# A change to a kernel

A Trainium2 kernel in Tile. Each change is traced through the code before it is run; then its result is given, and at the end why.

## The inputs

From the reference program:

~~~python
D_MODEL = 1024
BATCH = 1
SEQ = 256
DEPTH = 1
CHUNK = 64
D_SSM = D_MODEL // 2
SSM_GROUP = 16
N_GROUPS = D_SSM // SSM_GROUP
STATE = 64
N_HEADS = 8
HEAD_DIM = 64
D_ATTN = N_HEADS * HEAD_DIM
D_IN = D_SSM + 3 * D_ATTN
D_FF = 4 * D_MODEL
Q_BLOCK = 128
EPS = 1e-6
DT_MIN = 1e-3
DT_MAX = 1e-1
DEPTH_2 = 2
CONF_WIDTH = 512
CONF_KERNEL = 31
SC_WIDTH = 512
SC_KERNEL = 3
MLA_HEADS = 8
QK_NOPE = 64
QK_ROPE = 32
V_HEAD = 64
Q_LORA = 384
KV_LORA = 256
MLA_WIDTH = MLA_HEADS * V_HEAD
ROPE_THETA = 10000.0
N_BRANCH = 3
LN_EPS = 1e-5
RMS_EPS = 1e-6
DEEPNORM_ALPHA = (2 * DEPTH_2) ** 0.25
DEEPNORM_BETA = (8 * DEPTH_2) ** -0.25
ADA_SCALE = 0.5
IN_SIZES = (2 * CONF_WIDTH, CONF_WIDTH, 3 * SC_WIDTH, SC_WIDTH, Q_LORA, KV_LORA, QK_ROPE, MLA_WIDTH, N_BRANCH * D_MODEL)
D_IN_2 = 2 * CONF_WIDTH + CONF_WIDTH + 3 * SC_WIDTH + SC_WIDTH + Q_LORA + KV_LORA + QK_ROPE + MLA_WIDTH + N_BRANCH * D_MODEL
_drawn_inputs = setup_inputs
def setup_inputs(seed=0):
    out = dict(first_inputs(seed))
    for name, value in second_inputs(seed + 1).items():
        if name != "x":
            out[name + "_2"] = value
    return out
def setup_inputs(seed=0):
    import zlib
    import numpy as np
    out = dict(_drawn_inputs(seed))
    spreads = {}
    factors = {'norm_mix': 5.242,
     'A_re': 200.0,
     'A_im': 3.214,
     'log_dt': 3.423,
     'B_re': 4.565,
     'B_im': 4.572,
     'C_re': 4.59,
     'C_im': 4.588,
     'b_glu': 8.0,
     'b_gate': 8.0,
     'norm_mlp': 3.313,
     'norm_final': 2.754,
     'b_ada_2': 8.0,
     'conv_a_w_2': 3.494,
     'conv_a_b_2': 8.0,
     'ln_a_g_2': 8.0,
     'ln_a_b_2': 8.0,
     'w_a_out_2': 3.21,
     'q_norm_g_2': 8.0,
     'kv_norm_g_2': 8.0,
     'w_uq_2': 8.0,
     'w_ukv_2': 4.176,
     'w_c_out_2': 4.274}
    for name, (base, spread) in spreads.items():
        noise = np.random.default_rng([zlib.crc32(name.encode()), seed]).standard_normal(out[name].shape)
        drawn = base * np.exp(spread * noise) if base else spread * noise
        out[name] = __import__('jax').numpy.asarray(drawn.astype(out[name].dtype))
    for name, factor in factors.items():
        out[name] = (out[name] * factor).astype(out[name].dtype)
    return out
~~~

## The kernel

This version passes the check below. Parts that the changes do not touch are left out, as marked.

~~~python
import math
from contextlib import ExitStack, nullcontext
import numpy as np
import concourse.bass as bass
import concourse.tile as tile
from concourse import mybir
F32 = mybir.dt.float32
F32R = mybir.dt.float32r
I32 = mybir.dt.int32
AF = mybir.ActivationFunctionType
ALU = mybir.AluOpType
PSUM = bass.MemoryType.PSUM
ADD, SUB, MUL, MAX, MIN = ALU.add, ALU.subtract, ALU.mult, ALU.max, ALU.min
P = 128
T = 256
D = 1024
KT = 8
MAGIC = 1.5 * 2.0**23
BIG = -1.0e30
EPS = 1e-6
LN_EPS = 1e-5
ALPHA = 4.0**0.25
TWO_PI = 2.0 * math.pi
# ... lines 24 to 29 stand in the diff
def _wblk(w, c0, c1, k0=0, k1=None):
    k1 = w.shape[0] if k1 is None else k1
    b = w[k0:k1, c0:c1].reshape((k1 - k0) // P, P, c1 - c0)
    return b.transpose(1, 0, 2).reshape(P, -1)
class Pack:
    def __init__(self):
        self.parts, self.at, self.n = [], {}, 0
    def add(self, name, a):
        a = np.asarray(a)
        a = a.reshape(P, -1)
        self.at[name] = (self.n, a.shape[1])
        self.n += a.shape[1]
        self.parts.append(a)
    def array(self):
        return np.ascontiguousarray(np.concatenate(self.parts, axis=1))
def layout(inp):
    g = {k: np.asarray(v) for k, v in inp.items()}
    arrays = {}
    x = g["x"][0]
    arrays["xT"] = np.ascontiguousarray(x.T.reshape(KT, P, T).transpose(1, 0, 2))
    def ssm(a):
        return a.reshape(16, 2 * 64).T
# ... lines 52 to 54 left out
    p1.add("log_dt", ssm(np.broadcast_to(g["log_dt"][0][:, None], (32, 64))))
    p1.add("norm_mix", _cols(g["norm_mix"][0]))
    p1.add("iota", np.broadcast_to(np.arange(64, dtype=np.float32), (P, 64)))
    p1.add("c", _cols(g["c_2"][0]))
    p2, pb = Pack(), Pack()
    for n in ("B_re", "B_im"):
        pb.add(n, g[n][0].reshape(16, P, 16).transpose(1, 0, 2))
    for n in ("C_re", "C_im"):
        pb.add(n, g[n][0].transpose(0, 2, 1).reshape(16, P, 16).transpose(1, 0, 2))
    pb.add("D", _cols(g["D_skip"][0]))
    p2.add("ident", np.eye(P, dtype=np.float32))
    pb.add("ident32", np.tile(np.eye(32, dtype=np.float32), (4, 1)))
    q = np.arange(P)[:, None]
    s = np.arange(T)[None, :]
    m05 = np.concatenate([(s[:, :P] < q), (s < q + P)], axis=1).astype(np.float32) * np.float32(0.5)
    pb.add("m05", m05)
    big = np.where(s - P <= q, 0.0, BIG).astype(np.float32)
    p2.add("big", big)
    d1 = np.zeros((P, 386), np.float32)
# ... lines 74 to 76 left out
    perm = np.zeros((P, P), np.float32)
# ... lines 78 to 91 left out
    for l in range(NLAYER):
        p3.add(f"b_ada{l}", _cols(g["b_ada_2"][l]))
        p3.add(f"caw{l}", g["conv_a_w_2"][l].reshape(31, 4, P).transpose(2, 1, 0))
# ... lines 95 to 97 left out
        p3.add(f"cbw{l}", g["conv_b_w_2"][l].reshape(3, 4, P).transpose(2, 1, 0))
        p3.add(f"qng{l}", _cols(g["q_norm_g_2"][l]))
        p3.add(f"kvg{l}", _cols(g["kv_norm_g_2"][l]))
        p3.add(f"lng{l}", _cols(g["ln_g_2"][l]))
        p3.add(f"lnb{l}", _cols(g["ln_b_2"][l]))
    packs = {"p1": p1, "pb": pb, "p2": p2, "p3": p3}
    for k, p in packs.items():
        arrays[k] = p.array()
    arrays["pos"] = np.ascontiguousarray(g["positions_2"])
    chunks = []
    def put(kind, kt, cols, a):
        assert a.shape == (P, kt * cols), (kind, a.shape, kt, cols)
        chunks.append((kind, kt, cols, a))
    def colblk(kind, w, c0, c1, n=128):
        for c in range(c0, c1, n):
            put(kind, w.shape[0] // P, n, _wblk(w, c, c + n))
    w_in = g["w_in"][0]
    colblk("u", w_in, 0, 512)
    colblk("k", w_in, 1024, 1536)
    colblk("q", w_in, 512, 1024)
    for k in range(4):
        put("v", 2, 512, _wblk(w_in, 1536, 2048, 256 * k, 256 * k + 256))
    colblk("gate", g["w_gate"][0], 0, 2048)
    colblk("glu", g["w_glu"][0], 0, 512, 256)
    for i in range(4):
        for n, k in (("w_up_attn", "upa"), ("w_up_ssm", "ups")):
            put(k, 4, 256, _wblk(g[n][0], 256 * i, 256 * i + 256))
    colblk("wout", g["w_out"][0], 0, 1024)
    ada = []
    for l in range(NLAYER):
        wa = g["w_ada_2"][l]
        ada.append([("ada%d" % l, 1, 1024, _wblk(wa, 1024 * r, 1024 * r + 1024, P * k, P * k + P))
                    for r in range(3) for k in range(KT)])
    for i in range(32):
        put("ff1", 8, 128, _wblk(g["w_ff1"][0], 128 * i, 128 * i + 128))
        if i % 2:
            chunks.append(ada[0][i // 2])
    w = g["w_ff2"][0]
    for c in range(8):
        for k in range(4):
            put("ff2", 8, 128, _wblk(w, 128 * c, 128 * c + 128, 1024 * k, 1024 * k + 1024))
            if k < 3 and 3 * c + k < 16:
                chunks.append(ada[1][3 * c + k])
    for l in range(NLAYER):
        w = g["w_in_2"][l]
        colblk("a2", w, 512, 1024)
        at = len(chunks) - 1
        chunks[at:at] = ada[l][16:]
        colblk("a1", w, 0, 512)
        lat = np.concatenate([w[:, 3584:4224]] + [w[:, 4224:4256]] * 4, axis=1)
        colblk("lat", lat, 0, 768)
        colblk("cg", w, 4256, 4768)
        wq = g["w_uq_2"][l].reshape(384, 8, 96)
        wq = np.concatenate([wq[:, :, :64].reshape(384, 512), wq[:, :, 64:].reshape(384, 256)], axis=1)
        colblk("uq", wq, 0, 768, 256)
        wkv = g["w_ukv_2"][l].reshape(256, 8, 128)
        wkv = np.concatenate([wkv[:, :, :64].reshape(256, 512), wkv[:, :, 64:].reshape(256, 512)], axis=1)
        colblk("ukv", wkv, 0, 1024, 512)
        colblk("xb", w, 1536, 2048)
        colblk("gc", w, 2560, 3072)
        colblk("gb", w, 2048, 2560)
        colblk("bg", w, 3072, 3584)
        colblk("ag", w, 1024, 1536)
        for i in range(24):
            put("ml", 8, 128, _wblk(w, 4768 + 128 * i, 4896 + 128 * i))
# ... lines 163 to 175 stand in the diff
        self.nc, self.w, self.meta = nc, w, meta
        self.raw_pool = es.enter_context(tc.tile_pool(name="wraw", bufs=nraw))
        self.h_pool = es.enter_context(tc.tile_pool(name="wh", bufs=nsplit))
        self.l_pool = es.enter_context(tc.tile_pool(name="wl", bufs=nsplit))
        self.nraw, self.nsplit, self.nada, self.ada_pool = nraw, nsplit, 0, None
        self.raw, self.hl = {}, {}
        self.n_dma = self.n_split = self.n_used = 0
    def load_to(self, n, half=None):
        if half == 1:
            t, src, F = self.first
            self.nc.sync.dma_start(t[:, F // 2:], src[:, F // 2:])
            return
        while self.n_dma < min(n, len(self.meta)):
            i = self.n_dma
            kind, kt, cols, off = self.meta[i]
            F = kt * cols
            pool, tag = (self.ada_pool, "ada") if self.is_ada(i) else (self.raw_pool, "raw")
            t = pool.tile([P, F], F32, name=f"raw{i}", tag=tag)
            src = self.w[off:off + P * F].rearrange("(p f) -> p f", p=P)
            if half == 0:
                self.first = t, src, F
                self.nc.sync.dma_start(t[:, :F // 2], src[:, :F // 2])
            else:
                self.nc.sync.dma_start(t, src)
            self.raw[i] = t
            self.n_dma += 1
    def split_to(self, n):
        while self.n_split < min(n, len(self.meta)):
            i = self.n_split
            kind, kt, cols, _ = self.meta[i]
            self.n_split += 1
            if self.is_ada(i):
                continue
# ... lines 209 to 216 stand in the diff
                self.nc.scalar.copy(h[:, s], raw[:, s])
                self.nc.vector.tensor_tensor(l[:, s], raw[:, s], h[:, s].bitcast(F32), SUB)
            self.hl[i] = (h, l)
    def take(self, kind):
        i = self.n_used
        k, kt, cols, _ = self.meta[i]
        assert k == kind, (i, k, kind)
        self.n_used += 1
        self.split_to(i + 1)
        h, l = self.hl.pop(i)
        r = lambda t: t.rearrange("p (k c) -> p k c", k=kt)
        return r(h), r(l)
    def take_raw(self, kind):
        i = self.n_used
        assert self.meta[i][0] == kind, (i, self.meta[i], kind)
        self.n_used += 1
        self.load_to(i + 1)
        return self.raw.pop(i)
    def ahead(self):
        n, j, cnt = len(self.meta), self.n_used, 0
        while j < n and cnt < self.nsplit - 1:
            cnt += not self.is_ada(j)
            j += 1
        self.split_to(j)
        j, raw, ada = self.n_used, 0, 0
        while j < n:
            if self.is_ada(j):
                ada += 1
            elif j >= self.n_split:
                raw += 1
            if raw > self.nraw or ada > self.nada:
                break
            j += 1
        self.load_to(j)
    def is_ada(self, i):
        return self.meta[i][0].startswith("ada")
def program(nc, tc, aps, at, meta, out, dbg=None):
    with ExitStack() as es:
        _program(nc, tc, es, aps, at, meta, out, dbg or {})
def _program(nc, tc, es, aps, at, meta, out, dbg):
    V, A, G, PE = nc.vector, nc.scalar, nc.gpsimd, nc.tensor
    mm, act = PE.matmul, A.activation
    tt, ts, stt = V.tensor_tensor, V.tensor_scalar, V.scalar_tensor_tensor
    scan = V.tensor_tensor_scan
    const = es.enter_context(tc.tile_pool(name="const", bufs=1))
    hlp = es.enter_context(tc.tile_pool(name="hl", bufs=1))
    res = es.enter_context(tc.tile_pool(name="res", bufs=1))
    small = es.enter_context(tc.tile_pool(name="small", bufs=2))
# ... lines 265 to 271 left out
    def nm(s):
        uid[0] += 1
        return f"{s}_{uid[0]}"
    def debug(name, ap):
        if name in dbg:
            nc.sync.dma_start(dbg[name], ap)
# ... lines 278 to 289 left out
    W = Weights(nc, tc, es, aps["w"], meta)
# ... lines 291 to 298 left out
    b1 = b1s.enter_context(tc.tile_pool(name="b1", bufs=1))
# ... lines 300 to 310 left out
    ident = par("ident")
    tasks, deferred = [], []
# ... lines 313 to 315 left out
    def queued(i):
        return tc.issue_after(i.ins) if i is not None else nullcontext()
    def behind():
        return tc.issue_after(tail[-1]) if tail else nullcontext()
    def tick():
# ... lines 321 to 327 left out
        for t in list(tasks):
            if next(t, StopIteration) is StopIteration:
                tasks.remove(t)
    def drain(gen=None):
        while (gen in tasks) if gen is not None else (tasks or deferred):
            tick()
    def mm3(ps, h, l, xh, xl, first, last):
        mm(ps, h, xh, start=first, stop=False)
        mm(ps, h, xl, start=False, stop=False)
        i = mm(ps, l, xh, start=False, stop=last)
        if last:
            tail[:] = [i.ins]
    def hl_tiles(n, tag, pool=hlp):
        return (pool.tile([P, n, T], F32R, name=nm("H"), tag="H" + tag),
                pool.tile([P, n, T], F32R, name=nm("L"), tag="L" + tag))
    def mmtile():
        return pmm.tile([P, 2, T], F32, name=nm("mm"), tag="mm")
    def trtile():
        return ptr.tile([P, 512], F32, name=nm("tr"), tag="tr")
    def sctile():
        return psc.tile([P, 512], F32, name=nm("sc"), tag="sc")
    def sttile():
        return pst.tile([P, 512], F32, name=nm("st"), tag="st")
    def kth(x, k):
        return x[k] if isinstance(x, list) else x[:, k, :]
    def proj(kind, xh, xl, evac):
        ps = mmtile()
        ntile = 0
        while ntile < 2:
            h, l = W.take(kind)
            n = h.shape[1]
            for c in range(h.shape[2] // P):
                s = slice(c * P, c * P + P)
                for k in range(n):
                    mm3(ps[:, ntile, :], h[:, k, s], l[:, k, s], kth(xh, k), kth(xl, k), k == 0, k == n - 1)
                ntile += 1
            W.ahead()
            if ntile == 2:
# ... lines 366 to 380 stand in the diff
        return small.tile([P, n], F32, name=nm(name), tag=f"col{name}{n}")
    def stat_mm(ps, src, k, n):
        nj = min(4, n)
        j = k % nj
        mm(ps[32 * j:32 * j + 32, :src.free_size()], ones[:, :32], src, start=k < nj, stop=k + nj >= n)
    def stat_rows(ps, parts, more=None):
        w = max(o for _, o in parts) + T
        sb = one.tile([P, 512], F32, name=nm("stsb"), tag="stsb")
        r = max(r for r, _ in parts)
        if len({r for r, _ in parts}) == 1:
            A.copy(sb[:r, :w], ps[:r, :w])
        else:
            for r, o in parts:
                A.copy(sb[:r, o:o + T], ps[:r, o:o + T])
        nar = trtile()
        i = 0
        for r, o in parts:
            for q in range(2):
                mm(nar[:, i:i + 1], sb[:r, o + q * P:o + q * P + P], ones32[:r, :], start=True, stop=not more)
                if more:
                    mm(nar[:, i:i + 1], more[o // T][:, q * P:q * P + P], ones[:, 0:1], start=False, stop=True)
# ... lines 402 to 404 left out
    def bcast(cols):
        bs = []
        for i, c in enumerate(cols):
            b = one.tile([P, P], F32, name=nm("bc"), tag=f"bc{i}")
            if i % 2:
                act(b, ones, AF.Copy, scale=c)
            else:
                bc_last[:] = [ts(b, ones, c, None, MUL)]
            bs.append(b)
        ps = trtile()
        for i, b in enumerate(bs):
            mm(ps[:, i * P:i * P + P], b, ident, start=True, stop=True)
        return ps
    def split_scaled(h, l, src, sc):
        act(h, src, AF.Copy, scale=sc)
        stt(l, src, sc, h.bitcast(F32), MUL, SUB)
# ... lines 421 to 474 left out
        for _ in range(8):
# ... lines 476 to 526 left out
        act(nsin, nsin, AF.Sin, scale=-w)
        act(cosT, cosT, AF.Sin, bias=halfpi, scale=-w)
# ... lines 529 to 562 left out
    def s5_pe_tables(q):
        Z, H, KT = Zs[q % 2], Hs[q % 2], KTs[q % 2]
# ... lines 565 to 570 left out
        ps = sctile()
# ... lines 572 to 575 left out
        kv = ps[:, 0:P].rearrange("p (n c) -> p n c", n=4)
# ... lines 577 to 590 left out
    def mix_stats():
        for p in range(2):
            sqs = []
            for q in (2 * p, 2 * p + 1):
                sq = small.tile([P, 2, T], F32, name=nm("sq"), tag="sq")
# ... lines 596 to 607 left out
        ps = bcast([rn[:, 0:1], rn[:, 1:2]])
        A.copy(Rm, ps[:, :T])
    mix = mix_stats()
    for _ in mix:
        pass
    for _ in s5_numbers():
# ... lines 614 to 628 left out
    for _ in range(2):
# ... lines 630 to 670 left out
    def attn1():
        st = {}
        def scores(h):
# ... lines 674 to 677 left out
            be = b1w.tile([P, 384], F32, name=nm("be"), tag="abe")
            act(be, ps[:, 0:384], AF.Tanh, scale=1.0 / 16)
            F = Fb[h % 2]
# ... lines 681 to 696 left out
        def av(h):
# ... lines 698 to 706 left out
            if h % 2:
                i = h // 2
                yah.append(b1.tile([P, T], F32R, name=f"yah{i}", tag=f"kT{i}"))
                yal.append(b1.tile([P, T], F32R, name=f"yal{i}", tag=f"qT{i}"))
# ... lines 711 to 723 left out
    def s5_run():
        sh = [P, 2, 4, 64]
        for q in range(4):
# ... lines 727 to 733 left out
            H, KT = Hs[q % 2], KTs[q % 2]
# ... lines 735 to 794 left out
    drain(at1)
    drain(s5g)
# ... lines 797 to 811 left out
    for _ in range(2):
        proj("glu", gh, gl, evac_glu)
    debug("ys", ysh.bitcast(F32))
    mh, ml = hl_tiles(KT, "8")
# ... lines 816 to 819 left out
        def ev_a(ps, t=t, i=i):
            stt(t, gth[:, 8 + 2 * i:10 + 2 * i, :], 1.0, ps, ADD, MUL)
        def ev_s(ps, t=t, t2=t2, s=s):
# ... lines 823 to 829 left out
    W.nada = NADA
    W.ada_pool = es.enter_context(tc.tile_pool(name="wada", bufs=NADA))
    ms = ExitStack()
    mp = ms.enter_context(tc.tile_pool(name="mlp", bufs=1))
    mw = ms.enter_context(tc.tile_pool(name="mlpw", bufs=2))
# ... lines 835 to 841 left out
    def sqtile(sqst, src, k):
        sq = mw.tile([P, T], F32, name=nm("sq1"), tag="sq1")
        i = act(sq, src, AF.Square)
        if k < KT - 1:
            defer(lambda: stat_mm(sqst, sq, k, KT - 1))
        return sq, i
    def square_later(sqst, src, i):
        sq = small.tile([P, 2, T], F32, name=nm("sq"), tag="sq")
        act(sq, src, AF.Square)
        def later():
            for c in range(2):
                stat_mm(sqst, sq[:, c, :], 2 * i + c, KT)
        defer(later)
    def evac_out(ps):
        i = cnt_o[0]
        cnt_o[0] += 1
        s = slice(2 * i, 2 * i + 2)
# ... lines 859 to 862 left out
    for _ in range(4):
        proj("wout", mh, ml, evac_out)
    debug("h1", h1)
    load_pack(const, "p3")
    def mlp_stats():
        yield
        yield
        nar = stat_rows(sqs, [(P, 0)])
        ts(ms1, nar[:, 0:2], 1.0 / D, EPS, MUL, ADD)
        yield
        ps = bcast([ms1[:, 0:1], ms1[:, 1:2]])
        for i in range(4):
            s = slice(2 * i, 2 * i + 2)
            tt(h1[:, s, :], h1[:, s, :], ps[:, :T].unsqueeze(1).broadcast_to([P, 2, T]), MUL)
    ada = [const.tile([P, 24], F32, name=f"ada{l}") for l in range(NLAYER)]
    crep = const.tile([P, KT, 32], F32, name="crep")
    ca = small.tile([P, KT], F32, name="cact", tag="cact")
    act(ca, par("c"), AF.Tanh, scale=0.5)
    stt(ca, ca, 1.0, par("c"), ADD, MUL)
    ts(ca, ca, 0.5, None, MUL)
    V.tensor_copy(crep, ca.unsqueeze(2).broadcast_to([P, KT, 32]))
    ada_st = {}
    def ada_done(l, r, ps):
        sb = one.tile([P, T], F32, name=nm("adasb"), tag="adasb")
        A.copy(sb, ps)
        def later():
            tp = trtile()
            for b in range(2):
                PE.transpose(tp[:, b * P:b * P + P], sb[:, b * P:b * P + P], ident)
            v = lambda ap: ap[:, 8 * r:8 * r + 8].rearrange("p (j b) -> p b j", b=2)
            tt(v(ada[l]), tp[:, :T].rearrange("p (b j s) -> p b j s", b=2, s=32)[:, :, :, 0],
               v(par(f"b_ada{l}")), ADD)
        defer(later)
    def ada_step(l, i):
        r, k = divmod(i, KT)
        raw = W.take_raw(f"ada{l}")
        if k == 0:
            ada_st["ps"] = pada.tile([P, T], F32, name=nm("ada"), tag="ada")
        ps = ada_st["ps"]
        for j in range(4):
            mm(ps[32 * j:32 * j + 32, :], crep[:, k, :], raw[:, T * j:T * j + T], start=k == 0, stop=k == KT - 1)
        if k == KT - 1:
            ada_done(l, r, ps)
    def ada_step_v(l, i):
        r, k = divmod(i, KT)
        raw = W.take_raw(f"ada{l}")
        if k == 0:
            ada_st["acc"] = mw.tile([P, D], F32, name=nm("adaacc"), tag="adaacc", bufs=1)
        acc = ada_st["acc"]
        if k == 0:
            ts(acc, raw, ca[:, k:k + 1], None, MUL)
        else:
            stt(acc, raw, ca[:, k:k + 1], acc, MUL, ADD)
        if k == KT - 1:
            def later():
                ps = pada.tile([P, T], F32, name=nm("ada"), tag="ada")
                for j in range(4):
                    mm(ps[32 * j:32 * j + 32, :], ones[:, :32], acc[:, T * j:T * j + T], start=True, stop=True)
# ... lines 921 to 926 left out
    V.tensor_copy(identr, ident)
    V.tensor_copy(bigr, par("big"))
    def rope_tables(pool):
        pi = pool.tile([P, T], I32, name="posi", tag="r")
        A.dma_start(pi, aps["pos"].broadcast_to([P, T]))
        an, k, ab = (pool.tile([P, T], F32, name=n, tag=g) for n, g in (("ang", "q"), ("angk", "q"), ("anga", "r")))
        V.tensor_copy(an, pi)
        ts(an, an, par("inv"), None, MUL)
        ts(k, an, 1.0 / TWO_PI, MAGIC, MUL, ADD)
        ts(k, k, MAGIC, None, SUB)
        c1 = 6.28125
        c2 = float(np.float32(round((TWO_PI - c1) * 2**22) / 2.0**22))
# ... lines 939 to 944 left out
        act(cosr, ab, AF.Sin, bias=halfpi, scale=-1.0)
    rope_tables(mw)
    tasks.append(mlp_stats())
# ... lines 948 to 958 left out
    for i in range(16):
        ps = mmtile()
        for c in range(2):
            h, l = W.take("ff1")
            for k in range(KT):
                mm3(ps[:, c, :], h[:, k, :], l[:, k, :], nh[:, k, :], nl[:, k, :], k == 0, k == KT - 1)
            W.ahead()
# ... lines 966 to 970 left out
    h2 = res.tile([P, KT, T], F32, name="h2", tag="resid")
    sqf = sttile()
    for i in range(4):
        for c in range(2):
            ps = mmtile()[:, 0, :]
            for kc in range(4):
                h, l = W.take("ff2")
# ... lines 978 to 981 left out
                hold = None
                if kc == 3:
                    tt(h2[:, k, :], ps, h1[:, k, :], ADD)
                    sq, i_sq = sqtile(sqf, h2[:, k, :], k)
                    hold = i_sq if k == KT - 1 else None
                if hold is None:
                    W.ahead()
# ... lines 989 to 991 left out
    drain()
    debug("h2", h2)
    uh, ul = hl_tiles(KT, "8")
    s1, ga = col(KT, "s1"), col(KT, "ga")
    stt(s1, ada[0][:, 8:16], 1.0, par("norm_final"), ADD, MUL)
    ts(ga, par("norm_final"), ALPHA, None, MUL)
    nar = stat_rows(sqf, [(P, 0)], [sq])
    a, b = col(2), col(2, "b")
    ib, ib2 = col(2, "ib"), col(2, "ib2")
    V.reciprocal(ib, ms1)
    stt(ib2, ib, 1.0 / D, ib, MUL, MUL)
    tt(a, nar[:, 0:2], ib2, MUL)
    ts(a, a, EPS, None, ADD)
    y = rsqrt_n(a, 2)
    tt(b, y, ib, MUL)
    RF = bcast([b[:, 0:1], b[:, 1:2]])[:, :T]
    hold = bc_last[0]
    with queued(i_sq), queued(hold):
        W.ahead()
    for k in range(KT):
        t = mw.tile([P, T], F32, name=nm("t"), tag="q")
        sh = ada[0][:, k:k + 1]
        stt(t, h2[:, k, :], s1[:, k:k + 1], RF, MUL, MUL)
        act(uh[:, k, :], t, AF.Identity, bias=sh)
        i_ul = stt(ul[:, k, :], t, sh, uh[:, k, :].bitcast(F32), ADD, SUB)
    xa = h2
    with queued(i_ul):
        for k in range(KT):
            stt(xa[:, k, :], h2[:, k, :], ga[:, k:k + 1], RF, MUL, MUL)
    ms.close()
    debug("xa", xa)
    for l in range(NLAYER):
        last = l == NLAYER - 1
# ... lines 1025 to 1030 stand in the diff
            return lw.tile([P, 2, T], F32, name=nm(tag), tag=tag, **kw)
        def counted(f):
            cnt = [0]
            def g(ps):
                i = cnt[0]
                cnt[0] += 1
                f(ps, i, slice(2 * i, 2 * i + 2))
            return g
        tha = t4("tha")
        apad = lp.tile([P, 4, 286], F32, name=nm("apad"))
        CC = lp.tile([P, 4, 2, T], F32, name=nm("CC"), tag="CC")
        G.memset(apad[:, :, 0:30], 0.0)
        cw = lp.tile([P, 4, 31], F32, name=nm("cw"))
        ts(cw, par(f"caw{l}").rearrange("p (c k) -> p c k", k=31), 0.5, None, MUL)
        def half_tanh(dst):
            return counted(lambda ps, i, s: act(dst[:, s, :], ps, AF.Tanh, scale=0.5))
        ev = half_tanh(tha)
        with queued(hold):
            proj("a2", uh, ul, ev)
        ps = mmtile()
        for c in range(2):
            h, lo = W.take("a2")
            for k in range(KT):
                mm3(ps[:, c, :], h[:, k, :], lo[:, k, :], uh[:, k, :], ul[:, k, :], k == 0, k == KT - 1)
            W.ahead()
            if c == 0:
                for n in range(16, 24):
                    ada_step(l, n)
                W.ahead()
            tick()
        ev(ps)
        ev = counted(lambda ps, i, s: stt(apad[:, s, 30:286], tha[:, s, :], 1.0, ps, ADD, MUL))
        for _ in range(2):
            proj("a1", uh, ul, ev)
        ags = t4("ags")
        ready = []
        def conv_a():
            n = 0.0
            for ct in range(4):
                o = CC[:, ct, 0, :]
                ts(o, apad[:, ct, 30:286], cw[:, ct, 30:31], par(f"cab{l}")[:, ct:ct + 1], MUL, ADD)
                for k in range(30):
                    stt(o, apad[:, ct, k:k + T], cw[:, ct, k:k + 1], o, MUL, ADD)
                    n += 1
                    if n >= CONV_PACE:
                        n -= CONV_PACE
                        yield
                act(CC[:, ct, 1, :], o, AF.Square)
            yield
            st = sttile()
            for ct in range(4):
                stat_mm(st, CC[:, ct].rearrange("p a t -> p (a t)"), ct, 4)
            yield
            nar = stat_rows(st, [(P, 0), (P, T)])
            r4 = ln_cols(nar, 512)
            yield
            while not ready:
                yield
            ps = bcast(r4)
            RM = lp.tile([P, 512], F32, name=nm("RM"), tag="RM")
            A.copy(RM, ps)
            for hf in range(2):
                s = slice(2 * hf, 2 * hf + 2)
                b2 = lambda o: RM[:, o:o + T].unsqueeze(1).broadcast_to([P, 2, T])
                z, w = CC[:, s, 0, :], CC[:, s, 1, :]
                tt(z, z, b2(0), MUL)
                tt(z, z, b2(T), SUB)
                for ct in (2 * hf, 2 * hf + 1):
                    ts(CC[:, ct, 0, :], CC[:, ct, 0, :], par(f"lag{l}")[:, ct:ct + 1],
                       par(f"lab{l}")[:, ct:ct + 1], MUL, ADD)
                act(w, z, AF.Tanh, scale=0.5)
                yield
                stt(w, w, 1.0, z, ADD, MUL)
                tt(w, w, ags[:, s, :], MUL)
                split_scaled(yah2[:, s, :], yal2[:, s, :], w, 0.25)
        def ln_cols(nar, n):
            a, b, c = col(4, "lna"), col(2, "lnb"), col(2, "lnc")
            ts(a, nar[:, 0:4], 1.0 / n, None, MUL)
            tt(b, a[:, 0:2], a[:, 0:2], MUL)
            stt(b, a[:, 2:4], LN_EPS, b, ADD, SUB)
            y = rsqrt_n(b, 2)
            tt(c, a[:, 0:2], y, MUL)
            return [y[:, 0:1], y[:, 1:2], c[:, 0:1], c[:, 1:2]]
        qlh, qll = t4("A4h", F32R), t4("A4l", F32R)
        kvhl = t4("kv", F32R)
        kvh, kvl = kvhl[:, 0:2, :], kvhl[:, 2:4, :]
        kpe = lp.tile([P, T], F32, name=nm("kpe"))
        stl = sttile()
        def f_lat(ps, i, s):
            for c in range(2):
                t = 2 * i + c
                src = ps[:, c, :]
                if t == 5:
                    A.copy(kpe, src)
                    continue
# ... lines 1126 to 1131 left out
                sq = lw.tile([P, T], F32, name=nm("lsq"), tag="lsq")
                act(sq, src, AF.Square)
                defer(lambda sq=sq, j=j, o=o: mm(stl[32 * j:32 * j + 32, o:o + T], ones[:, :32], sq,
                                                  start=True, stop=True))
        conv = conv_a()
        tasks.append(conv)
        ev = counted(f_lat)
        for _ in range(3):
            proj("lat", uh, ul, ev)
        cgs = t4("cgs")
        def twice_silu(dst):
            def f(ps, i, s):
                act(dst[:, s, :], ps, AF.Tanh, scale=0.5)
                stt(dst[:, s, :], dst[:, s, :], 1.0, ps, ADD, MUL)
            return counted(f)
        rq = lp.tile([P, 8], F32, name=nm("rq"))
        Rkv = lp.tile([P, T], F32, name=nm("Rkv"))
        def lat_stats():
            yield
            nar = stat_rows(stl, [(96, 0), (64, T)])
            a = col(4, "lst")
            ts(a[:, 0:2], nar[:, 0:2], 1.0 / 384, EPS, MUL, ADD)
            ts(a[:, 2:4], nar[:, 2:4], 1.0 / 256, EPS, MUL, ADD)
            y = rsqrt_n(a, 4)
            ts(rq[:, 0:2], y[:, 0:2], 96.0 ** -0.5, None, MUL)
            ts(rq[:, 2:4], y[:, 0:2], -(96.0 ** -0.5), None, MUL)
            V.tensor_copy(rq[:, 4:6], y[:, 2:4])
            yield
            ps = bcast([rq[:, 4:5], rq[:, 5:6]])
            A.copy(Rkv, ps[:, :T])
        tasks.append(lat_stats())
        ev = twice_silu(cgs)
        for _ in range(2):
# ... lines 1165 to 1175 left out
        for _ in range(3):
            proj("uq", qlh, qll, ev)
        h, lo = W.take("ukv")
# ... lines 1179 to 1190 left out
        h, lo = W.take("ukv")
# ... lines 1192 to 1206 left out
        def attn2():
# ... lines 1208 to 1216 left out
            st = {}
            def scores(h):
# ... lines 1219 to 1233 left out
                for t in range(2):
                    act(p[:, segs[t]], ps[:, segs[t]], AF.Exp, bias=mx[:, 2 + t:3 + t], scale=rq[:, t:t + 1],
                        accum_out=mx[:, 4 + t:5 + t])
# ... lines 1237 to 1277 left out
        xbs = t4("tha")
        gx = lp.tile([P, 4, 258], F32, name=nm("gx"), tag="gx")
        G.memset(gx[:, :, 0:2], 0.0)
        yb = t4("yb")
        ev = counted(lambda ps, i, s: A.copy(xbs[:, s, :], ps))
        for _ in range(2):
            proj("xb", uh, ul, ev)
        def f_gc(ps, i, s):
            tt(gx[:, s, 2:258], ps, xbs[:, s, :], MUL)
            for ct in (2 * i, 2 * i + 1):
                w = par(f"cbw{l}")[:, 3 * ct:3 * ct + 3]
                o = yb[:, ct, :]
                ts(o, gx[:, ct, 2:258], w[:, 2:3], None, MUL)
                stt(o, gx[:, ct, 1:257], w[:, 1:2], o, MUL, ADD)
                stt(o, gx[:, ct, 0:256], w[:, 0:1], o, MUL, ADD)
        ev = counted(f_gc)
        for _ in range(2):
            proj("gc", uh, ul, ev)
        ev = counted(lambda ps, i, s: tt(yb[:, s, :], ps, yb[:, s, :], MUL))
        for _ in range(2):
            proj("gb", uh, ul, ev)
        ybh, ybl = t4("gx", F32R), t4("tha", F32R)
        def f_bg(ps, i, s):
            w = wtile()
            act(w, ps, AF.Tanh, scale=0.5)
            stt(w, w, 1.0, ps, ADD, MUL)
            tt(yb[:, s, :], yb[:, s, :], w, MUL)
            split_scaled(ybh[:, s, :], ybl[:, s, :], yb[:, s, :], 0.5)
        ev = counted(f_bg)
        for _ in range(2):
            proj("bg", uh, ul, ev)
        ev = twice_silu(ags)
        for _ in range(2):
            proj("ag", uh, ul, ev)
        ready.append(True)
        mlt = lp.tile([P, 24, T], F32, name=nm("mlt"), tag="mlt")
        ev = half_tanh(mlt)
        for i in range(12):
            ps = mmtile()
            for c in range(2):
                h, lo = W.take("ml")
                for k in range(KT):
                    mm3(ps[:, c, :], h[:, k, :], lo[:, k, :], uh[:, k, :], ul[:, k, :], k == 0, k == KT - 1)
                W.ahead()
                if c:
                    ev(ps)
                tick()
        drain()
# ... lines 1326 to 1331 stand in the diff
            acc = wtile("acc")
            for b, (xh_, xl_) in enumerate(((yah2, yal2), (ybh, ybl), (och, ocl))):
                def ev(ps, b=b, acc=acc, i=i, s=s):
                    g = mlt[:, 8 * b + 2 * i:8 * b + 2 * i + 2, :]
                    if b == 0:
                        stt(acc, g, 1.0, ps, ADD, MUL)
                        return
                    w = wtile()
                    stt(w, g, 1.0, ps, ADD, MUL)
                    tt(acc, acc, w, ADD)
# ... lines 1342 to 1347 stand in the diff
            ps = mmtile()[:, 0, :]
            h, lo = W.take("wo")
            for j in range(KT):
                mm3(ps, h[:, j, :], lo[:, j, :], mh[:, j, :], ml_[:, j, :], j == 0, j == KT - 1)
            stt(RR[:, k, 0, :], ps, ada[l][:, 16 + k:17 + k], xa[:, k, :], MUL, ADD)
# ... lines 1353 to 1359 stand in the diff
        nar = stat_rows(str_, [(P, 0), (P, T)], [RR[:, KT - 1, 0, :], RR[:, KT - 1, 1, :]])
        ps = bcast(ln_cols(nar, D))
        hold = bc_last[0]
        with queued(i), queued(hold):
# ... lines 1364 to 1403 stand in the diff
    from concourse.bass_utils import run_bass_kernel_spmd
    arrays, at, meta = layout(inputs)
    nc = bacc.Bacc("TRN2", target_bir_lowering=False, num_devices=1)
    aps, feed = {}, {}
# ... lines 1408 to 1416 stand in the diff
~~~

## The check

Each version is built for the chip and then run in the instruction-level simulator with its race detector on. The run must end, and the outputs must be finite and agree with the reference within bounds. A version can fail by a data race, a semaphore race, a deadlock, NaN or inf, wrong values, a read of memory that it has not written, or a refusal by the build. The simulator fills memory that was never written with NaN and refuses most reads of bytes that still belong to an earlier tile. Tile gives a tile its slot at its first write; tiles of one tag take their slots in the order in which the code first writes them, while other ready work may be reordered; a deadlock over slots is found when the kernel is built.

## Change 1, to the kernel above

~~~diff
--- before.py
+++ after.py
@@ -24,6 +24,7 @@
 NLAYER = 2
 CONV_PACE = 3.5
 NADA = 3
+OUT = (P, 2, D)
 ATTN_PACE = (1, 1)
 def _cols(v):
     return np.ascontiguousarray(v.reshape(-1, P).T)
@@ -163,13 +164,21 @@
         for i in range(4):
             for n in ("w_a_out_2", "w_b_out_2", "w_c_out_2"):
                 put("out", 4, 256, _wblk(g[n][l], 256 * i, 256 * i + 256))
-        colblk("wo", g["w_o_2"][l], 0, 1024)
+        w = g["w_o_2"][l]
+        if l < NLAYER - 1:
+            colblk("wo", w, 0, 1024)
+            continue
+        for c in range(2):
+            for k in range(4):
+                put("wz" if c and k == 3 else "wo", 2, 512,
+                    _wblk(w, 512 * c, 512 * c + 512, 256 * k, 256 * k + 256))
     meta, off, flat = [], 0, []
     for kind, kt, cols, a in chunks:
         meta.append((kind, kt, cols, off))
         flat.append(np.ascontiguousarray(a).reshape(-1))
         off += kt * cols * P
     arrays["w"] = np.concatenate(flat)
+    arrays["rows"] = np.concatenate([g["ln_g_2"][-1], g["ln_b_2"][-1]]).reshape(1, 2 * D)
     return arrays, {k: p.at for k, p in packs.items()}, meta
 class Weights:
     def __init__(self, nc, tc, es, w, meta, nraw=5, nsplit=3):
@@ -209,8 +218,11 @@
             self.load_to(i + 1)
             F = kt * cols
             raw = self.raw.pop(i)
-            h = self.h_pool.tile([P, F], F32R, name=f"h{i}", tag="h")
-            l = self.l_pool.tile([P, F], F32R, name=f"l{i}", tag="l")
+            if kind == "wz":
+                h, l = (self.spare.tile([P, F], F32R, name=f"{c}{i}", tag="A4" + c) for c in "hl")
+            else:
+                h = self.h_pool.tile([P, F], F32R, name=f"h{i}", tag="h")
+                l = self.l_pool.tile([P, F], F32R, name=f"l{i}", tag="l")
             step = 512 if i < 2 else 1024
             for a in range(0, F, step):
                 s = slice(a, min(F, a + step))
@@ -366,15 +378,19 @@
                 evac(ps)
             tick()
     def rsqrt_n(a, n):
-        yi = small.tile([P, n], I32, name=nm("rs_i"), tag="rs_i")
-        t = small.tile([P, n], F32, name=nm("rs_t"), tag="rs_t")
-        y = small.tile([P, n], F32, name=nm("rs_y"), tag="rs_y")
+        yi = small.tile([P, n], I32, name=nm("rs_i"), tag=f"rs_i{n}")
+        ah = small.tile([P, n], F32, name=nm("rs_a"), tag=f"rs_a{n}")
+        t = small.tile([P, n], F32, name=nm("rs_t"), tag=f"rs_t{n}")
         ts(yi, a.bitcast(I32), -0.5, 1597463007.0, MUL, ADD)
+        ts(ah, a, -0.5, None, MUL)
         cur = yi.bitcast(F32)
-        for _ in range(3):
-            tt(t, cur, cur, MUL)
-            stt(t, t, -0.5, a, MUL, MUL)
-            stt(y, t, 1.5, cur, ADD, MUL)
+        for i in range(3):
+            y = small.tile([P, n], F32, name=nm("rs_y"), tag=f"rs_y{n}{i}")
+            cs = [slice(j, j + 1) for j in range(n)]
+            for c in cs:
+                stt(t[:, c], cur[:, c], ah[:, c], cur[:, c], MUL, MUL)
+            for c in cs:
+                stt(y[:, c], t[:, c], 1.5, cur[:, c], ADD, MUL)
             cur = y
         return y
     def col(n, name="col"):
@@ -1025,6 +1041,7 @@
         ls = ExitStack()
         lp = ls.enter_context(tc.tile_pool(name=f"l{l}", bufs=1))
         lw = ls.enter_context(tc.tile_pool(name=f"lw{l}", bufs=2))
+        W.spare = lp
         def t4(tag, dt=F32, n=4):
             return lp.tile([P, n, T], dt, name=nm(tag), tag=tag)
         def wtile(tag="w", **kw):
@@ -1326,6 +1343,25 @@
         debug(f"ya{l}", yah2.bitcast(F32))
         debug(f"yb{l}", ybh.bitcast(F32))
         debug(f"yc{l}", och[1].bitcast(F32))
+        if last:
+            gb = lp.tile([P, 2, D], F32, name="gbrow", tag="CC")
+            nc.sync.dma_start(gb.rearrange("p a d -> p (a d)"), aps["rows"].broadcast_to([P, 2 * D]))
+            xt = [lp.tile([P, D], F32, name=f"xt{t}", tag=("cgs", "ags")[t]) for t in range(2)]
+            gr = lp.tile([P, D], F32, name="grow", tag="yb")
+            def by_token():
+                for t in range(2):
+                    for j in range(2):
+                        ps = trtile()
+                        for k in range(4):
+                            PE.transpose(ps[:, k * P:k * P + P], xa[:, 4 * j + k, t * P:t * P + P], ident)
+                        A.copy(xt[t][:, 512 * j:512 * j + 512], ps)
+                        yield
+                for j in range(2):
+                    c = 16 + 4 * j
+                    ps = bcast([ada[l][:, c + i:c + i + 1] for i in range(4)])
+                    A.copy(gr[:, 512 * j:512 * j + 512], ps)
+                    yield
+            tasks.append(by_token())
         mh, ml_ = hl_tiles(KT, "8")
         for i in range(4):
             s = slice(2 * i, 2 * i + 2)
@@ -1342,6 +1378,64 @@
                     if b == 2:
                         split_scaled(mh[:, s, :], ml_[:, s, :], acc, 0.5)
                 proj("out", xh_, xl_, ev)
+        if last:
+            drain()
+            R = lp.tile([P, 2, D], F32, name="R", tag="mlt")
+            st = [[col(4, f"s{t}"), col(4, f"q{t}")] for t in range(2)]
+            junk = lp.tile([P, 512], F32, name="junk", tag="gx")
+            def zmm(ps, h, lo, t, k, j, c):
+                s = slice(t * P, t * P + P)
+                mm(ps, mh[:, k, s], h[:, j, c], start=k == 0, stop=False)
+                mm(ps, mh[:, k, s], lo[:, j, c], start=False, stop=False)
+                mm(ps, ml_[:, k, s], h[:, j, c], start=False, stop=k == KT - 1)
+            def zevac(ps, t, c, n):
+                r = R[:, t, c]
+                tt(r, ps, gr[:, c], MUL)
+                stt(r, r, 1.0, xt[t][:, c], MUL, ADD, accum_out=st[t][0][:, n:n + 1])
+                act(junk[:, :c.stop - c.start], r, AF.Square, accum_out=st[t][1][:, n:n + 1])
+            def znorm(t, n):
+                sm, sq = st[t]
+                m, k, e, v = (col(1, f"z{i}{t}") for i in "mkev")
+                if n == 3:
+                    tt(sm[:, 1:2], sm[:, 0:1], sm[:, 1:2], ADD)
+                    tt(sq[:, 1:2], sq[:, 0:1], sq[:, 1:2], ADD)
+                ts(m, sm[:, n - 1:n], sm[:, n - 2:n - 1], 1.0 / D, ADD, MUL)
+                ts(e, m, m, LN_EPS, MUL, SUB)
+                stt(k, sq[:, n - 2:n - 1], 1.0 / D, e, MUL, SUB)
+                stt(v, sq[:, n - 1:n], 1.0 / D, k, MUL, ADD)
+                y = rsqrt_n(v, 1)
+                o = lp.tile([P, D], F32, name=f"xo{t}", tag=("tha", "kv")[t])
+                for i, c in enumerate(ZC[t]):
+                    e = (G if ZE[t][i] else V).scalar_tensor_tensor
+                    e(R[:, t, c], R[:, t, c], m, gb[:, 0, c], SUB, MUL)
+                    e(o[:, c], R[:, t, c], y, gb[:, 1, c], MUL, ADD)
+                    (nc.sync if i % 2 else nc.scalar).dma_start(out[:, t, c], o[:, c])
+            ZC = ([slice(0, 512), slice(512, 1024)], [slice(0, 384), slice(384, 704), slice(704, 1024)])
+            ZE = ((1, 1), (1, 0, 0))
+            full, c0 = slice(0, 512), slice(0, 512)
+            ps = [mmtile().rearrange("p a t -> p (a t)") for _ in range(2)]
+            for i in range(4):
+                h, lo = W.take("wo")
+                for j in range(2):
+                    for t in range(2):
+                        zmm(ps[t], h, lo, t, 2 * i + j, j, full)
+                W.ahead()
+            for t in range(2):
+                zevac(ps[t], t, c0, 0)
+            hs = [W.take("wz" if i == 3 else "wo") for i in range(4)]
+            ps = mmtile().rearrange("p a t -> p (a t)")
+            for k in range(KT):
+                zmm(ps, *hs[k // 2], 0, k, k % 2, full)
+            zevac(ps, 0, slice(512, 1024), 1)
+            znorm(0, 2)
+            for n in range(2):
+                ps = mmtile()[:, 0, :]
+                for k in range(KT):
+                    zmm(ps, *hs[k // 2], 1, k, k % 2, slice(256 * n, 256 * n + 256))
+                zevac(ps, 1, slice(512 + 256 * n, 768 + 256 * n), 1 + n)
+            znorm(1, 3)
+            ls.close()
+            continue
         RR = lp.tile([P, KT, 2, T], F32, name=nm("RR"), tag="mlt")
         str_ = sttile()
         for k in range(KT):
@@ -1353,7 +1447,6 @@
             i = act(RR[:, k, 1, :], RR[:, k, 0, :], AF.Square)
             if k < KT - 1:
                 W.ahead()
-            if k < KT - 1:
                 defer(lambda k=k: stat_mm(str_, RR[:, k].rearrange("p a t -> p (a t)"), k, KT - 1), 1 if k < 6 else 0)
             tick()
         drain()
@@ -1364,40 +1457,30 @@
             W.ahead()
         g, b = par(f"lng{l}"), par(f"lnb{l}")
         b2 = lambda o: ps[:, o:o + T].unsqueeze(1).broadcast_to([P, 2, T])
-        if not last:
-            uh, ul = hl_tiles(KT, "8")
-            g1, bb = col(KT, "s1"), col(KT, "ga")
-            sc = ada[l + 1]
-            stt(g1, sc[:, 8:16], 1.0, g, ADD, MUL)
-            stt(bb, sc[:, 8:16], 1.0, b, ADD, MUL)
-            tt(bb, bb, sc[:, 0:8], ADD)
-            xa = res.tile([P, KT, T], F32, name="xa1", tag="resid")
-            g3, b3 = col(KT, "g3"), col(KT, "b3")
-            ts(g3, g, ALPHA, None, MUL)
-            ts(b3, b, ALPHA, None, MUL)
-        else:
-            xo = lp.tile([P, KT, T], F32, name="xo", tag="CC")
+        uh, ul = hl_tiles(KT, "8")
+        g1, bb = col(KT, "s1"), col(KT, "ga")
+        sc = ada[l + 1]
+        stt(g1, sc[:, 8:16], 1.0, g, ADD, MUL)
+        stt(bb, sc[:, 8:16], 1.0, b, ADD, MUL)
+        tt(bb, bb, sc[:, 0:8], ADD)
+        xa = res.tile([P, KT, T], F32, name="xa1", tag="resid")
+        g3, b3 = col(KT, "g3"), col(KT, "b3")
+        ts(g3, g, ALPHA, None, MUL)
+        ts(b3, b, ALPHA, None, MUL)
         for i in range(4):
             s = slice(2 * i, 2 * i + 2)
             z = RR[:, s, 0, :]
             tt(z, z, b2(0), MUL)
             tt(z, z, b2(T), SUB)
             for k in (2 * i, 2 * i + 1):
-                zk = RR[:, k, 0, :]
-                if last:
-                    act(xo[:, k, :], zk, AF.Identity, bias=b[:, k:k + 1], scale=g[:, k:k + 1])
-                else:
-                    w = RR[:, k, 1, :]
-                    act(w, zk, AF.Identity, bias=bb[:, k:k + 1], scale=g1[:, k:k + 1])
-                    A.copy(uh[:, k, :], w)
-                    i_ul = tt(ul[:, k, :], w, uh[:, k, :].bitcast(F32), SUB)
-            if last:
-                nc.sync.dma_start(out[:, s, :], xo[:, s, :])
-        if not last:
-            with queued(i_ul):
-                for k in range(KT):
-                    ts(xa[:, k, :], RR[:, k, 0, :], g3[:, k:k + 1], b3[:, k:k + 1], MUL, ADD)
-            debug("xa1", xa)
+                w = RR[:, k, 1, :]
+                act(w, RR[:, k, 0, :], AF.Identity, bias=bb[:, k:k + 1], scale=g1[:, k:k + 1])
+                A.copy(uh[:, k, :], w)
+                i_ul = tt(ul[:, k, :], w, uh[:, k, :].bitcast(F32), SUB)
+        with queued(i_ul):
+            for k in range(KT):
+                ts(xa[:, k, :], RR[:, k, 0, :], g3[:, k:k + 1], b3[:, k:k + 1], MUL, ADD)
+        debug("xa1", xa)
         ls.close()
 def kernel(**inputs):
     import concourse.bacc as bacc
@@ -1408,9 +1491,9 @@
     for name, a in arrays.items():
         feed["in_" + name] = a
         aps[name] = nc.dram_tensor("in_" + name, a.shape, mybir.dt.from_np(a.dtype), kind="ExternalInput").ap()
-    out = nc.dram_tensor("out_0_dram", (P, KT, T), F32, kind="ExternalOutput").ap()
+    out = nc.dram_tensor("out_0_dram", OUT, F32, kind="ExternalOutput").ap()
     with tile.TileContext(nc) as tc:
         program(nc, tc, aps, at, meta, out)
     r = run_bass_kernel_spmd(nc, [feed], core_ids=[0])
     y = np.asarray(r.results[0]["out_0_dram"])
-    return np.ascontiguousarray(y.transpose(2, 1, 0).reshape(1, T, D))
+    return np.ascontiguousarray(y.transpose(1, 0, 2).reshape(1, T, D))
~~~

### Trace

1. The hunks in the diff's order:
   - `OUT = (P, 2, D)`: the output shape.
   - `layout`: the last layer's `w_o_2` becomes 8 chunks of kt 2 × 512 columns, the last of kind "wz". There is a new DRAM array `rows`, 1×2048.
   - `split_to`: "wz" takes h and l from `self.spare`, tags A4h/A4l.
   - `rsqrt_n`: tags per n and per iteration, a new tile `ah`, column-wise `stt`.
   - `W.spare = lp` in each layer.
   - `by_token`: gb in CC, xt in cgs/ags, gr in yb, ptr banks.
   - Last-layer tail: R in mlt, junk in gx, outputs in tha/kv, three groups of pmm banks, Pool `scalar_tensor_tensor`, DMAs from SP and ACT.
   - Layer 0 tail: the `last` branches go.
   - The host transposes (1, 0, 2).

2. Chunk order against takes. The last layer puts (c=0, k=0..3) as wo, then (c=1, k=0..2) as wo and (c=1, k=3) as wz. The program takes "wo" four times in the i loop, then `W.take("wz" if i == 3 else "wo")` gives wo, wo, wo, wz. The assert in `take` holds for all eight. `put` asserts (P, 2·512): `_wblk` of a 256×512 block gives two row blocks of 512, so 1024 columns. Layer 0 keeps 8×128 chunks and its own loop.

3. Contraction index. In the first half, `zmm(ps[t], h, lo, t, 2 * i + j, j, full)` uses rows 256i + 128j, which is k = 2i + j: i=0 gives 0,1, i=1 gives 2,3, and i=3 gives 6,7. In the second half `hs[k // 2]` with `k % 2` matches: k=5 takes hs[2], block 1, rows 640 to 767. `start=k == 0` falls only on the hi·hi product and `stop` on the last product at k=7. The stationary operand is mh[:, k, s], 128 features × 128 tokens, and the moving one is 512 outputs. The result is tokens × outputs, 512 fp32, exactly one bank.

4. Do two open groups clear each other's bits? The Trainium skill (PSUM) says that `first_mm` clears the whole 2 KiB bank on the quadrants written. ps[0] and ps[1] are separate `mmtile()` tiles, each padded to one bank, so the clears do not meet. For t=1, n=0 and n=1 also have their own tiles, and only 256 columns of each are written and read. The number of pmm buffers is in omitted lines. Two groups open at once need two, which the printed lines cannot show.

5. Do the h slots run out? nsplit is 3. After trip i of the first half, `ahead` splits two past n_used: after i=3, n_used=4 and chunks 4 and 5 are split. Chunk 4 follows chunk 1's slot and chunk 5 follows chunk 2's. Taking chunk 6 needs chunk 3's slot, whose reads are the matmuls already traced in i=3. Chunks 4, 5 and 6 then occupy all three slots and stay live to the end, and chunk 7 would need a fourth. It is "wz", so it goes to `self.spare`. Could `ahead` split wz early, while A4h is still read? That needs n_used ≥ 6, and no `ahead` follows the hs takes. It is split at its own take, after the "out" projections. The tile is 1024 fp32, the same as `t4("A4h", F32R)`. `W.spare` is the last layer's `lp`, still open. All raw chunks fit nraw=5.

6. Tag reuse in lp, sizes in fp32: gb 2048 in CC (4·2·256 = 2048). xt 1024 in cgs/ags (1024). gr 1024 in yb. R 2048 in mlt (6144). junk 512 in gx (1032). xo 1024 in tha and kv (1024). No tag grows.
   Readers of the former tiles: CC and ags belong to `conv_a` and cgs to attention, all finished by the `drain()` after the ml loop. yb is last read in `f_bg`. ybh (gx) and ybl (tha) are last read by the "out" projections, before junk and the xo tiles. mlt is last read in the out evacuations, before R. kv held the latents, read by "ukv", and then vt2, read by attention. The tags of yah2 and och are left out. If one is A4h or kv, its last reads are in the "out" projections, ahead of the new writers. If och sits in cgs, the copy into xt waits for the out matmuls, which need no ptr bank, so no cycle closes.

7. `by_token`. Transposes of xa[:, 4j+k, token half t] go to columns k·128, and the copy goes to 512j, so xt[t][token, feature] is in natural feature order. Does `bcast` give a row? b[p, m] = c[p], and b.T @ ident puts c[n] at every partition. Columns 16+4j+i are the gate of feature block 4j+i, as in the old `ada[l][:, 16 + k:17 + k]`. Four pieces of 128 fill 512. The task has 6 yields, and the twelve ticks of the "out" projections finish it before `zevac` reads gr or xt.

8. `zevac`. `tt(r, ps, gr)` has one PSUM input. Then `stt(r, r, 1.0, xt, MUL, ADD, accum_out=...)` gives ps·gate + xa, the old residual, with a row sum. The op order leaves ADD as the second operator, so a reduce by op1 would also be a sum. The Square pass writes q.
   Columns: t=0 writes n=0,1 and t=1 writes 0,1,2. `znorm(0, 2)` reads columns 1 and 0. `znorm(1, 3)` first adds 0 into 1, then reads 2 and 1. No unwritten column is read.

9. Statistics: e = m² − eps, k = q[n−2]/D − e, v = q[n−1]/D + k = E[x²] − m² + eps. The sign of eps is right. The final (R − m)·g, then ·y + b, is LN with ln_g at gb[:, 0] and ln_b at gb[:, 1]; `rows` concatenates g then b. The SP DMA fills gb before use through a tracked dependency.

10. `rsqrt_n`: ah = −a/2, t = (cur·ah)·cur, y = (t + 1.5)·cur: the same Newton step. The loop covers every column before y is read. Each iteration has its own tag, so no y overwrites the cur it reads. Returned columns are in rs_y{n}2 with two buffers. Users consume them before two more of that n. For layer 0's tail, `ln_cols` with n=2 is used at once in `bcast`.

11. Engine rules. Pool `scalar_tensor_tensor` touches R, m, gb, y and o, all SBUF, so the PSUM ban is met. Two consecutive Pool instructions share R, but each partition stays in its own core, so the cross-core warning does not apply. All operands start at partition 0, so VectorE's quadrant hazard is absent. Does the Pool builder accept this op? The Trainium skill does not say, and the printed kernel uses Pool only for `memset`.

12. Output: ZC[0] covers 0..1024 in two slices and ZC[1] in three (384, 320, 320). ZE lengths are 2 and 3. Token t·128+p sits at out[p, t], and the host transpose (1, 0, 2) then reshape restores it. Each DMA reads o after its own writer.

13. Space: the small pool gains short tiles. At about 32 bytes each, there are roughly 15 more rsqrt tags and 12 col tags at two buffers, near 2 KiB. The total cannot be formed.

14. Layer 0 tail: merging the two `if k < KT - 1` keeps the behaviour. The non-last branch is unchanged apart from naming. The last layer leaves by `ls.close()` and `continue`, so `ada[l + 1]` is never indexed past the end.

15. Weighing. No fault was found in values, slots or order. The riskiest new access is the wz split into A4h/A4l. It closes because no `ahead` follows the hs takes and the "out" reads come earlier. Left over are a build refusal (Pool op or space) and the unseen pmm count. The forecast is a pass.

Verdict before the run: it passes the check (chance of passing: 76 in 100).

### Result

The version was refused by the build.

~~~text
ValueError: I-12050: Engine Pool is invalid for TensorScalarPtr instruction. Must be DVE. A scalar_tensor_tensor runs only on the Vector engine (DVE), and the compiler refuses the program. Use nc.vector.scalar_tensor_tensor
  line 1496, in kernel: program(nc, tc, aps, at, meta, out)
  line 267, in program: _program(nc, tc, es, aps, at, meta, out, dbg or {})
  line 1430, in _program: znorm(0, 2)
  line 1410, in znorm: e(R[:, t, c], R[:, t, c], m, gb[:, 0, c], SUB, MUL)
~~~

## Trying a fix

The message says that Pool cannot carry a TensorScalarPtr instruction, which is what `scalar_tensor_tensor` becomes. Line 1430 is the call `znorm(0, 2)`, and line 1410 is the first use of `e` inside it. In the change, `ZE` begins with `(1, 1)`, so for t = 0, i = 0 the choice `G if ZE[t][i] else V` yields `G`, and the subtraction of `m` is refused while the program is being traced. The same choice gives Pool the second slice of t = 0 and the first of t = 1, with two such calls per slice. Step 11 left the question open. The repair here is to issue all ten calls on VectorE. Binding `e` to `V` at its one definition does that with the same operators and order, and `ZE` then has no use.

~~~diff
--- before.py
+++ after.py
@@ -1407,10 +1407,9 @@
                 o = lp.tile([P, D], F32, name=f"xo{t}", tag=("tha", "kv")[t])
                 for i, c in enumerate(ZC[t]):
-                    e = (G if ZE[t][i] else V).scalar_tensor_tensor
+                    e = V.scalar_tensor_tensor
                     e(R[:, t, c], R[:, t, c], m, gb[:, 0, c], SUB, MUL)
                     e(o[:, c], R[:, t, c], y, gb[:, 1, c], MUL, ADD)
                     (nc.sync if i % 2 else nc.scalar).dma_start(out[:, t, c], o[:, c])
             ZC = ([slice(0, 512), slice(512, 1024)], [slice(0, 384), slice(384, 704), slice(704, 1024)])
-            ZE = ((1, 1), (1, 0, 0))
             full, c0 = slice(0, 512), slice(0, 512)
             ps = [mmtile().rearrange("p a t -> p (a t)") for _ in range(2)]
~~~

All five slices now use an engine that the message itself names, with unchanged operands, so the arithmetic stays the same. Every operand is in SBUF and starts at partition 0. The patch adds no tile, slot or byte. The remaining risk is what the early refusal hid: the token 1 groups, the output DMAs, the slot order and the space total, whose counts rest partly on left-out lines. A pass is likely. Chance of passing: 82 in 100.

The patched version passed the check.

The run confirms that the tail builds and passes with all ten calls on VectorE; it was not run on a chip. The text of the try is loose about the name `e`: in `znorm` it is first the column tile that `ts(e, m, m, LN_EPS, MUL, SUB)` writes, and it is bound again to the engine's method in the loop. Line 1410 is therefore the first call through that method, not the first use of `e`, and the patch changes the second of two bindings. The patch cures the fault for the check. It gives up one part of the change, the sharing of the final normalisation between Pool and VectorE: six calls move, and the five slices and their DMAs stay. The likely pass is borne out, so nothing behind the refusal fails this check.

## Why change 1 failed

The deciding rule comes from the build's message: this operation exists on one engine, so legal operands cannot help. Before the change the printed `scalar_tensor_tensor` calls went through `stt`, which is bound to `V`, and the printed kernel gave Pool only `memset`. The build stopped at the first of six calls of the same kind, and the others would have met the same rule.

On a chip. The build refuses this version, so no program exists and nothing reaches a chip.

The trace in hindsight. Step 11 went wrong. It asked "Does the Pool builder accept this op?", left that without an answer, and the trace moved on to 76 for a pass. Operand memory, start partition and the Q7 core map were checked, but none of these shows that the engine has the instruction. The step itself noted that the printed kernel uses Pool only for `memset`, and the new line is the only printed one that binds the method to `G`. Step 15 named the build refusal as left over, yet ranked the wz split as the riskiest access. The recounts of the wz slots, the tag sizes, the statistics and the small-pool growth (27 tags on the printed lines, 1728 bytes at step 13's 32 bytes a tile and two buffers) hold, and the pass of the patched version agrees with them.

To carry over. When a change moves an instruction to another engine, check that the engine has that instruction before its operands. A `scalar_tensor_tensor` is accepted only on the Vector engine.
